# A change to a kernel

A Trainium2 kernel in Tile. Each change is traced through the code before it is run; then its result is given, and at the end why.

## The inputs

From the reference program:

~~~python
D_MODEL = 1024
BATCH = 1
SEQ = 256
DEPTH = 1
MEM_LEN = 256
POOL_WIDTH = D_MODEL // 2
POOL_WINDOWS = (2, 4, 8, 16)
POOL_GROUP = POOL_WIDTH // len(POOL_WINDOWS)
ATTN_WIDTH = D_MODEL - POOL_WIDTH
ATTN_HEAD_DIM = 64
ATTN_HEADS = ATTN_WIDTH // ATTN_HEAD_DIM
IN_WIDTH = POOL_WIDTH + 3 * ATTN_WIDTH
MOBA_BLOCK = 256
MOBA_TOPK = 3
Q_CHUNK = 16
XATTN_HEADS = 4
XATTN_HEAD_DIM = D_MODEL // XATTN_HEADS
D_FF = -(-8 * D_MODEL // (3 * 256)) * 256
DEEPNORM_ALPHA = (2.0 * DEPTH) ** 0.25
DEEPNORM_BETA = (8.0 * DEPTH) ** -0.25
LN_EPS = 1e-5
kernel_name = "hymba_pool_moba_deepnorm_layer"
_drawn_inputs = setup_inputs
def setup_inputs(seed: int = 0) -> dict:
    key = jax.random.key(seed)
    ks = jax.random.split(key, 20)
    f32 = jnp.float32
    nrm = lambda k, shape, s: jax.random.normal(k, shape, f32) * s
    L, D = DEPTH, D_MODEL
    return {
        "x": nrm(ks[0], (BATCH, SEQ, D), 1.0),
        "mem": nrm(ks[1], (BATCH, MEM_LEN, D), 1.0),
        "w_in": nrm(ks[2], (L, D, IN_WIDTH), D ** -0.5),
        "w_pool": nrm(ks[3], (L, len(POOL_WINDOWS), POOL_GROUP, POOL_GROUP), POOL_GROUP ** -0.5),
        "pool_scale": 1.0 + nrm(ks[4], (L, POOL_WIDTH), 0.02),
        "w_out": nrm(ks[5], (L, D, D), D ** -0.5 * DEEPNORM_BETA),
        "ln1_g": 1.0 + nrm(ks[6], (L, D), 0.02),
        "ln1_b": nrm(ks[7], (L, D), 0.02),
        "w_xq": nrm(ks[8], (L, D, D), D ** -0.5),
        "w_xkv": nrm(ks[9], (L, D, 2 * D), D ** -0.5),
        "w_xo": nrm(ks[10], (L, D, D), D ** -0.5 * DEEPNORM_BETA),
        "ln2_g": 1.0 + nrm(ks[11], (L, D), 0.02),
        "ln2_b": nrm(ks[12], (L, D), 0.02),
        "w_gate": nrm(ks[13], (L, D, D_FF), D ** -0.5),
        "w_up": nrm(ks[14], (L, D, D_FF), D ** -0.5),
        "w_down": nrm(ks[15], (L, D_FF, D), D_FF ** -0.5 * DEEPNORM_BETA),
        "ln3_g": 1.0 + nrm(ks[16], (L, D), 0.02),
        "ln3_b": nrm(ks[17], (L, D), 0.02),
    }
def setup_inputs(seed=0):
    import zlib
    import numpy as np
    out = dict(_drawn_inputs(seed))
    spreads = {}
    factors = {'pool_scale': 8.0,
     'ln1_b': 2.761,
     'ln2_g': 2.728,
     'ln2_b': 2.769,
     'ln3_g': 2.861,
     'ln3_b': 2.874}
    for name, (base, spread) in spreads.items():
        noise = np.random.default_rng([zlib.crc32(name.encode()), seed]).standard_normal(out[name].shape)
        drawn = base * np.exp(spread * noise) if base else spread * noise
        out[name] = __import__('jax').numpy.asarray(drawn.astype(out[name].dtype))
    for name, factor in factors.items():
        out[name] = (out[name] * factor).astype(out[name].dtype)
    return out
~~~

## The kernel

This version passes the check below. Parts that the changes do not touch are left out, as marked.

~~~python
from contextlib import ExitStack
import concourse.bass as bass
import concourse.tile as tile
from concourse import mybir
from concourse.masks import make_identity
from concourse._compat import with_exitstack
F32 = mybir.dt.float32
F32R = mybir.dt.float32r
AF = mybir.ActivationFunctionType
OP = mybir.AluOpType
AX = mybir.AxisListType
P = 128
D = 1024
S = 256
T = S // P
KD = D // P
CW = 256
HD = 64
XH = 4
DFF = 2816
FB = DFF // P
NFC = DFF // CW
WINDOWS = (2, 4, 8, 16)
PADW = 16
ALPHA = 2.0 ** 0.25
EPS = 1e-5
NEG = -3.0e38
RAW_BUFS, W_BUFS, LATE_BUFS = 7, 8, 1
A8_BUFS = 11
PR_BUFS = 6
BUSY = 7
MIXED = (2, 0)
CROSSED = (0,)
SINGLE = (2, 3, 6, 7)
DOWN = (1, 2, 3, 4, 5, 6, 7, 8, 10, 0, 9)
SUMMED = DOWN[:-2]
LAST = DOWN[-2:]
ALL = slice(None)
CUT = 640
def r32(t):
    return t.bitcast(F32)
class Stream:
    def __init__(self, nc, raw_pool, pool):
        self.nc, self.raw_pool, self.pool = nc, raw_pool, pool
        self.fourth, self.held_raw = {}, {}
        self.src, self.raws, self.tiles, self.homes = [], [], [], []
        self.loads, self.splits = {}, {}
        self.used, self.held = 0, True
        self.pace, self.asked = 1, 0
        self.cuts, self.casts = {}, {}
        self.homes_of, self.slots = {"ring": pool}, [[-1, "ring"] for _ in range(W_BUFS)]
        self.ahead, self.unsplit, self.apart = W_BUFS, [], False
    def add(self, src, parts=2):
        n = src.shape[1] // parts
        first = len(self.src)
        self.src += [src[:, i * n:(i + 1) * n, :] for i in range(parts)]
        return range(first, len(self.src))
    def add_fourth(self, src, of):
        number = len(self.src)
        self.src.append(src)
        self.fourth[number] = of
        self.held_raw[of] = number
        return number
    def before(self, number, load):
        self.loads.setdefault(number, []).append(load)
    def before_split(self, number, split):
        self.splits.setdefault(number, []).append(split)
    def fetch(self, upto, queue):
        while len(self.raws) < min(upto, len(self.src)):
# ... lines 70 to 75 left out
            else:
                raw = self.raw_pool.tile(self.shape(i), F32, tag="raw", name=f"w{i}r")
            if i in self.fourth:
                queue.dma_start(raw[:, 1:2, :], src)
            else:
                for s, q in self.cuts.get(i, [(slice(None), queue)]):
                    q.dma_start(raw[:, :, s], src[:, :, s])
            self.raws.append(raw)
    def shape(self, i):
        if i in self.fourth:
            i = self.fourth[i]
        return list(self.src[i].shape)
    def widen(self, kind, pool):
        self.homes_of[kind] = pool
        self.slots.append([-1, kind])
        self.ahead += 1
    def fetch_ahead(self):
        while len(self.raws) < len(self.src):
            i, done = len(self.raws), self.whole()
            waiting = [j for j in range(len(self.homes), i)
                       if self.held_raw.get(j, j) >= done]
            if len(waiting) >= RAW_BUFS:
                break
            self.fetch(i + 1, self.nc.sync)
    def narrow(self, kind):
        self.slots = [slot for slot in self.slots if slot[1] != kind]
        self.ahead -= 1
    def whole(self):
        return self.unsplit[0][0] if self.unsplit else len(self.tiles)
    def cast(self):
        nc, i = self.nc, len(self.tiles)
        for split in self.splits.pop(i, []):
            split()
        self.fetch(i + 1, nc.sync)
        raw = self.raws[i]
        slot = min(self.slots)
        slot[0], kind = i, slot[1]
        tags = [{"tag": "pair", "bufs": 3}] * 2 if kind == "spare" else [{"tag": "hi"}, {"tag": "lo"}]
        if kind == "last":
            _, n, width = shape = self.shape(i)
            both = self.homes_of[kind].tile([P, 2 * n, width], F32R, name=f"w{i}b", tag="a8")
            hi, lo = both[:, :n], both[:, n:]
        else:
            hi, lo = (self.homes_of[kind].tile(self.shape(i), F32R, name=f"w{i}{part}", **tag)
                      for part, tag in zip("hl", tags))
        for group in self.casts.get(i, [[slice(None)]]):
            for s in group:
                nc.scalar.copy(hi[:, :, s], raw[:, :, s])
            if i + 1 in self.fourth:
                self.fetch(i + 2, nc.sync)
                nxt = self.raws[i + 1]
                nc.vector.tensor_add(nxt[:, 0], self.raws[self.fourth[i + 1]][:, 0], nxt[:, 1])
            self.unsplit.append((i, hi, lo, slice(group[0].start, group[-1].stop)))
            if not self.apart:
                self.low()
        self.tiles.append((hi, lo))
        self.fetch_ahead()
    def low(self):
        if self.unsplit:
            i, hi, lo, s = self.unsplit.pop(0)
            self.nc.vector.tensor_sub(lo[:, :, s], self.raws[i][:, :, s], r32(hi[:, :, s]))
            self.fetch_ahead()
    def prepare(self, upto):
        while len(self.tiles) < min(upto, len(self.src)):
            self.cast()
        while self.whole() < min(upto, len(self.src)):
            self.low()
    def more(self, n=1):
        for _ in range(n):
            if len(self.tiles) < min(self.used + self.ahead, len(self.src)):
                self.cast()
    def next(self):
        if not self.held:
            self.prepare(min(self.used + self.ahead, len(self.tiles) + 1))
    def get(self, numbers, k):
        n = self.src[numbers[0]].shape[1]
        self.prepare(numbers[k // n] + 1)
        self.asked += 1
        if not self.held and self.asked % self.pace == 0:
            self.prepare(min(self.used + self.ahead, len(self.tiles) + 1))
        return self.parts_of(numbers, k)
    def parts_of(self, numbers, k):
        n = self.src[numbers[0]].shape[1]
        hi, lo = self.tiles[numbers[k // n]]
        return hi[:, k % n, :], lo[:, k % n, :]
    def rows(self, numbers):
        return sum(self.src[i].shape[1] for i in numbers)
    def done(self, numbers, k):
        n = self.src[numbers[0]].shape[1]
        if k % n == n - 1:
            self.used += 1
# ... lines 167 to 170 left out
):
    nc = tc.nc
    cp = ctx.enter_context(tc.tile_pool(name="const", bufs=1))
    dram = ctx.enter_context(tc.tile_pool(name="dram", bufs=1, space=bass.MemoryType.DRAM))
    rp = ctx.enter_context(tc.tile_pool(name="raw", bufs=RAW_BUFS, side="right"))
    wp = ctx.enter_context(tc.tile_pool(name="weights", bufs=W_BUFS))
    ap = ctx.enter_context(tc.tile_pool(name="acts", bufs=A8_BUFS))
    sp = ctx.enter_context(tc.tile_pool(name="small", bufs=3))
    pa = ctx.enter_context(tc.tile_pool(name="pacc", bufs=4, space=bass.MemoryType.PSUM))
    pb = ctx.enter_context(tc.tile_pool(name="pmisc", bufs=4, space=bass.MemoryType.PSUM))
    ctx.enter_context(tc.manual_schedule())
    early = ctx.enter_context(ExitStack())
    ep = early.enter_context(tc.tile_pool(name="early", bufs=1))
    def a8(name, dt=F32):
        return ap.tile([P, KD, S], dt, tag="a8", name=name)
    def bank(name):
        return pb.tile([P, 512], F32, tag="b", name=name)
    def accbank(name):
        return pa.tile([P, 512], F32, tag="acc", name=name)
    ws = Stream(nc, rp, wp)
    def cols(w, c):
        return ws.add(w[c])
    def rows(w, k0, c0, nk=1, width=D):
        return ws.add(w[k0 * P:(k0 + nk) * P, c0:c0 + width].rearrange("(k p) n -> p k n", p=P), 1)
    def block(w, at, shape):
        j, n = shape
        return w[at:at + P * j * n].rearrange("(p j n) -> p j n", p=P, j=j)
    c_qk = []
    for k in range(KD):
        if k < 3:
            first = [ws.add(block(w_qkv, (2 * k + j) * P * 512, (1, 512)), 1)[0] for j in range(2)]
            c_qk.append(range(first[0], first[1] + 1))
        else:
            c_qk.append(ws.add(block(w_qkv, k * P * 1024, (2, 512)), 1))
    c_v = [ws.add(block(w_qkv, (KD + i) * P * 1024, (2, 512)), 1) for i in range(KD // 2)]
    ws.cuts[0] = [(slice(0, 256), nc.scalar), (slice(256, 512), nc.scalar)]
    ws.casts[0] = [[slice(0, 128), slice(128, 256)], [slice(256, 512)]]
    c_u = [cols(w_u, c) for c in range(2)]
    c_xk = [cols(w_xk, c) for c in range(4)]
    mix_z = dram.tile([P, 2, len(MIXED), 512], F32, name="mix_z")
    mix_w = dram.tile([P, len(MIXED), 512], F32, name="mix_w")
# ... lines 212 to 216 left out
    for j in range(len(MIXED)):
        c_mix[j]["w"] = ws.add_fourth(mix_w[:, j:j + 1, :], c_mix[j]["y"])
    c_one = [rows(w_out, k, 0) for k in SINGLE]
    c_xv = [rows(w_xkv, k, D) for k in range(KD)]
    c_xq = [cols(w_xq, c) for c in range(4)]
    xo_z = dram.tile([P, 2, len(CROSSED), 512], F32, name="xo_z")
    xo_w = dram.tile([P, len(CROSSED), 512], F32, name="xo_w")
    c_xo = [{}]
    c_xo[0]["y"] = ws.add(w_xs[:, 0:2, 0, :], 1)[0]
    c_xo[0]["z"] = ws.add(xo_z[:, :, 0, :], 1)[0]
    c_xo[0]["o"] = ws.add(w_xs[:, 3, :, :], 1)[0]
    c_xo[0]["w"] = ws.add_fourth(xo_w[:, 0:1, :], c_xo[0]["y"])
    c_xone = [rows(w_xo, k, 0) for k in range(2 * len(CROSSED), KD)]
    c_gu = [ws.add(w_gu[c], 4) for c in range(NFC)]
    sum_z = dram.tile([P, 2, len(SUMMED), 512], F32, name="sum_z")
    sum_w = dram.tile([P, len(SUMMED), 512], F32, name="sum_w")
    c_dn = {}
    for j, c in enumerate(SUMMED):
        add = {"y": lambda: ws.add(w_sum[:, 0:2, j, :], 1)[0],
               "o": lambda: ws.add(w_sum[:, 3, j:min(j + 2, len(SUMMED)), :], 1)[0],
               "w": lambda: ws.add_fourth(sum_w[:, j:j + 1, :], c_dn[c]["y"]),
               "z": lambda: ws.add(sum_z[:, :, j, :], 1)[0]}
        c_dn[c] = {}
        for what in "ozyw" if c == SUMMED[-1] else "yowz" if j % 2 == 0 else "ywz":
            c_dn[c][what] = add[what]()
    for c in LAST:
        c_dn[c] = [ws.add(w_down[k * P:(k + 1) * P, :].rearrange("(k p) n -> p k n", p=P), 1)[0]
                   for k in (2 * c, 2 * c + 1)]
    xt = ap.tile([P, T, D], F32, tag="a8", name="xt")
    class Both:
        def __init__(self, name):
            self.tiles = [ap.tile([P, KD // 2, 2, S], F32R, tag="a8", name=f"{name}{i}") for i in range(2)]
        def parts(self, k, n, ts=ALL):
            t, j = self.tiles[k // 4], k % 4
            return t[:, j:j + n, 0, ts], t[:, j:j + n, 1, ts]
        def pair(self, k, ts=ALL):
            t, j = self.tiles[k // 4], k % 4
            return t[:, j, 0, ts], t[:, j, 1, ts]
        def both(self, k):
            return self.tiles[k // 4][:, k % 4].rearrange("p a s -> p (a s)")
    xT, mT = Both("xT"), Both("mT")
    def load_x():
        for t in range(T):
            nc.sync.dma_start(xt[:, t, :], x[t * P:(t + 1) * P, :])
    xr = a8("xr")
    home = [ap.tile([P, 4, 512], F32, tag="a8", name=f"wr{i}") for i in range(2)]
    ws.homes = [home[0][:, n:n + 1, :] for n in range(4)]
    ws.homes += [home[1][:, 0:1, :], home[1][:, 1:2, :], home[1][:, 2:4, :]]
    def load_xt(k, n=2):
        nc.sync.dma_start(xr[:, k:k + n, :], block(x_t, k * P * S, (n, S)))
    def split_xt(k, n=2):
        split(*xT.parts(k, n), xr[:, k:k + n, :])
    mr = []
    def load_mem():
        mr.append(a8("mr"))
        nc.sync.dma_start(mr[0], mem_t)
    def split_mem(k):
        split(*mT.parts(k, 4), mr[0][:, k:k + 4, :])
    pool_w = ep.tile([P, 4 * P + 4], F32, name="pool_w")
    psc = pool_w[:, 4 * P:]
    def load_pool():
        nc.sync.dma_start(pool_w, w_pool)
    gb, gbs = {}, {}
    def load_norm(tag, i, v):
        def load():
            if i not in gbs:
                gbs[i] = ap.tile([P, 2, D], F32, tag="a8", name=f"gb{i}")
            gb[tag, i] = gbs[i][:, "gb".index(tag), :]
            nc.sync.dma_start(gb[tag, i], v[None, :].to_broadcast([P, D]))
        return load
    ws.before(c_v[3][0], load_mem)
    for i in c_gu[1][:2]:
        ws.cuts[i] = [(slice(0, 256), nc.sync), (slice(256, 512), nc.sync)]
    ws.before(c_xk[1][0], load_pool)
    ws.before(c_mix[0]["y"], load_x)
    def begin_mix():
        nc.sync.dma_start(mix_z, w_mix[:, 1:3])
        nc.sync.dma_start(mix_w, w_mix[:, 1])
    def load_first():
        gbs[1] = ap.tile([P, 2, D], F32, tag="a8", name="gb1")
        nc.sync.dma_start(gbs[1], ln1[None, :, :].to_broadcast([P, 2, D]))
        gb["g", 1], gb["b", 1] = (gbs[1][:, i, :] for i in range(2))
    ws.before(c_xk[1][1], begin_mix)
    def begin_cross():
        nc.sync.dma_start(xo_z, w_xs[:, 1:3])
        nc.sync.dma_start(xo_w, w_xs[:, 1])
    turned = cp.tile([P, 2, KD], F32, name="turned")
# ... lines 304 to 310 left out
    THIRD = len(SUMMED) // 3
    def begin_sums(i):
        js = slice(i * THIRD, (i + 1) * THIRD)
        nc.sync.dma_start(sum_z[:, :, js], w_sum[:, 1:3, js])
    def begin_second(i):
        js = slice(i * THIRD, (i + 1) * THIRD)
        nc.sync.dma_start(sum_w[:, js], w_sum[:, 1, js])
    for i, c in enumerate((1, 2, 8)):
        ws.before(c_gu[c][0], lambda i=i: begin_sums(i))
        ws.before(c_gu[c][2], lambda i=i: begin_second(i))
    def add_to(dst, src):
        nc.gpsimd.dma_start(dst, src, accum_op=OP.add, max_dma_last_dim=8192)
    def add_quarters(i):
        js = slice(i * THIRD, (i + 1) * THIRD)
        add_to(sum_z[:, :, js], w_sum[:, 2:4, js])
        add_to(sum_w[:, js], sum_z[:, 1, js])
    ident = cp.tile([P, P], F32, name="ident")
    nc.vector.memset(ident, 0.0)
    make_identity(nc, ident, nomemset=True)
    ident_r = cp.tile([P, P], F32R, name="ident_r")
    nc.vector.tensor_copy(ident_r, ident)
    tri = ep.tile([P, S], F32, name="tri")
# ... lines 333 to 337 left out
    cnt = ep.tile([P, PADW], F32, name="cnt")
    nc.gpsimd.iota(cnt, pattern=[[1, PADW]], base=1, channel_multiplier=0,
                   allow_small_or_imprecise_dtypes=True)
    mhalf = cp.tile([P, 96], F32, name="mhalf")[:, 0:1]
    nc.vector.memset(mhalf, -0.5)
    upad = ep.tile([P, 4, PADW + S], F32, name="upad")
    nc.vector.memset(upad[:, :, :PADW], 0.0)
    fac = ep.tile([P, 4, PADW], F32, name="fac")
    def three(ps, w, y, start, stop, part=False):
        (wa, wb), (ya, yb) = w, y
        nc.tensor.matmul(ps, wa, ya, start=start, stop=False, skip_group_check=part)
        nc.tensor.matmul(ps, wa, yb, start=False, stop=False, skip_group_check=part)
        nc.tensor.matmul(ps, wb, ya, start=False, stop=stop, skip_group_check=part)
    def pair(hl, *ix):
        return hl[0][ix], hl[1][ix]
    def proj_both(pss, numbers, yT, group=KD):
        for k0 in range(0, KD, group):
# ... lines 355 to 360 left out
            for k in range(k0, k0 + group):
# ... lines 362 to 368 left out
                yield
    def proj_n(pss, numbers, yT, last=True):
        for k in range(KD):
            for t, ps in pss.items():
                three(ps, yT.pair(k, slice(t * P, (t + 1) * P)), ws.get(numbers, k), k == 0, k == KD - 1)
            if last:
                ws.done(numbers, k)
            yield
    def proj_rows(acc, chunks, get, pieces, first, last, free, again=False):
        last_k = sum(ws.rows(numbers) for numbers in chunks) - 1
        k0 = 0
        for numbers in chunks:
            nk = ws.rows(numbers)
            for t in sorted({piece[0] for piece in pieces}):
                for j in range(nk):
                    k = k0 + j
                    y = pair(get(k), ALL, slice(t * P, (t + 1) * P))
                    hi, lo = ws.get(numbers, j)
                    for piece in pieces:
                        if piece[0] == t:
                            s = slice(*piece[1:])
                            three(acc[piece], y, (hi[:, s], lo[:, s]), first and k == 0, last and k == last_k,
                                  again)
                    if free and t == pieces[-1][0]:
                        ws.done(numbers, j)
                    yield
            k0 += nk
    def run(gen, n=None):
        while n is None or n > 0:
            if next(gen, gen) is gen:
                return False
            n = None if n is None else n - 1
        return True
    def split(h, l, ps):
        nc.scalar.copy(h, ps)
        nc.vector.tensor_sub(l, ps, r32(h))
    def split_scaled(h, l, ps, scale):
        nc.scalar.mul(h, ps, scale)
        nc.vector.scalar_tensor_tensor(l, ps, scale, r32(h), op0=OP.mult, op1=OP.subtract)
    def transpose_tok(dst, tok, t, k0):
        ps = bank("tp")
        for k in range(4):
            nc.tensor.transpose(ps[:, k * P:(k + 1) * P], tok[:, (k0 + k) * P:(k0 + k + 1) * P], ident)
        ts = slice(t * P, (t + 1) * P)
        split(*dst.parts(k0, 4, ts), ps.rearrange("p (k t) -> p k t", k=4))
    def transpose_unit(dst, tok, t, k0):
        ps = bank("tp")
        for k in range(4):
            nc.tensor.transpose(ps[:, k * P:(k + 1) * P], tok[:, (k0 + k) * P:(k0 + k + 1) * P], ident)
        y = sp.tile([P, 4, P], F32, name="turn", tag="pr", bufs=PR_BUFS)
        for k in range(4):
            nc.scalar.activation(y[:, k, :], ps[:, k * P:(k + 1) * P], AF.Identity,
                                 bias=turned[:, 1, k0 + k:k0 + k + 1], scale=turned[:, 0, k0 + k:k0 + k + 1])
        hi, lo = dst.parts(k0, 4, slice(t * P, (t + 1) * P))
        nc.scalar.copy(hi, y)
        yield
        nc.vector.tensor_sub(lo, y, r32(hi))
    qkT = a8("qkT")
    qT, kT = qkT[:, 0:4, :], qkT[:, 4:8, :]
    def keep_busy(n):
        ps = bank("busy")
        spark = nc.const_aps.tensor(0.0, [P, P], F32)
        for _ in range(n):
            nc.tensor.matmul(ps[:, :P], spark, spark, start=True, stop=True)
    qk = [(accbank if i < 4 else bank)(f"pqk{i}") for i in range(8)]
    def keep_qk(i):
        dst, ps = qkT[:, i, :], qk[i]
        if i < 4:
            nc.scalar.mul(dst, ps[:, S:], HD ** -0.5)
            nc.vector.scalar_tensor_tensor(dst, ps[:, :S], HD ** -0.5, dst, op0=OP.mult, op1=OP.add)
        else:
            nc.scalar.copy(dst, ps[:, S:])
            nc.vector.tensor_add(dst, ps[:, :S], dst)
    def product_qk(k):
        x_hi, x_lo = xT.pair(k)
        first, last = k == 0, k == KD - 1
        def part(i):
            hl = ws.parts_of(c_qk[k], i // 4)
            return [w[:, i % 4 * P:(i % 4 + 1) * P] for w in hl]
        def high(i):
            nc.tensor.matmul(qk[i], part(i)[0], xT.both(k), start=first, stop=False, skip_group_check=True)
        def low(i):
            nc.tensor.matmul(qk[i][:, S:], part(i)[1], x_hi, start=False, stop=last, skip_group_check=True)
        def apart(two):
            for y, at in ((x_hi, slice(0, S)), (x_lo, slice(S, 2 * S))):
                for i in two:
                    nc.tensor.matmul(qk[i][:, at], part(i)[0], y, start=y is x_hi, stop=False, skip_group_check=True)
# ... lines 456 to 481 left out
        ws.before_split(c_qk[k][0], lambda k=k: split_xt(k))
# ... lines 483 to 499 left out
    ws.held = False
    for k in range(KD):
        ws.held = k >= 6
        product_qk(k)
    ws.held = False
    def exps(dst, src, mx, sign=1.0):
        sm = sp.tile([P, 2], F32, name="sm", bufs=6)
        for j in range(2):
            nc.scalar.activation(dst[:, j, :], src[:, j, :], AF.Exp, bias=mx[:, j:j + 1], scale=sign,
                                 accum_out=sm[:, j:j + 1])
        return sm
    def scaled(dst, sm):
        nc.vector.reciprocal(sm, sm)
        for j in range(2):
            nc.vector.tensor_scalar(dst[:, j, :], dst[:, j, :], sm[:, j:j + 1], None, op0=OP.mult)
    def negmax(src):
        mx = sp.tile([P, 2], F32, name="mx", bufs=6)
        nc.vector.tensor_reduce(mx, src, op=OP.max, axis=AX.X, negate=True)
        return mx
    probs = {}
    def scores(hq, t):
# ... lines 521 to 529 left out
        for j in range(2):
            pr = sp.tile([P, 2, S], F32, name="pr", bufs=PR_BUFS)[:, :, :w]
            mx = sp.tile([P, 2], F32, name="mx", bufs=6)
# ... lines 533 to 537 left out
        for pr, sm in todo:
            scaled(pr, sm)
    cT = ap.tile([P, 2, 4, S], F32R, tag="a8", name="cT")
    forms = ap.tile([P, len(MIXED), 8, P], F32, tag="a8", name="forms")
    pts, mixed = {}, {}
    def home_of(k):
        if k in SINGLE:
            return cT[:, 0, SINGLE.index(k), :], cT[:, 1, SINGLE.index(k), :]
        i, f = MIXED.index(k // 2), 2 * (k % 2)
        return forms[:, i, f:f + 2, :].rearrange("p t s -> p (t s)"), None
    def add_forms(q, eng=nc.vector):
        eng.tensor_sub(q[..., 4:6, :], q[..., 0:2, :], q[..., 1:4:2, :])
        eng.tensor_sub(q[..., 6, :], q[..., 5, :], q[..., 0, :])
        eng.tensor_add(q[..., 7, :], q[..., 2, :], q[..., 6, :])
    def mix_forms(i):
        t = ap.tile([P, 2, 8, P], F32R, tag="a8", name=f"mix{i}")
        mixed[i] = t[:, 0], t[:, 1]
        split(*mixed[i], forms[:, i])
    def probs_t(hp):
# ... lines 557 to 563 left out
        sb = sp.tile([P, 2, 512], F32, name="sb", tag="pair", bufs=3)
# ... lines 565 to 568 left out
    vt = sp.tile([P, T, 512], F32, name="vt", tag="pair", bufs=3)
    def attend(hp):
        s0, s1 = pts[hp]
        po = bank("po")
# ... lines 573 to 577 left out
        hi, lo = home_of(4 + hp)
# ... lines 579 to 583 left out
    def windows(c):
        cur, n = upad[:, 2 * c:2 * c + 2, :], 1
        for j, g in enumerate((2 * c, 2 * c + 1)):
            while n < WINDOWS[g]:
                nxt = ep.tile([P, 2, PADW + S], F32, name="win", bufs=4)
                nc.gpsimd.tensor_add(nxt[:, j:, 2 * n - 1:], cur[:, j:, 2 * n - 1:], cur[:, j:, n - 1:PADW + S - n])
                cur, n = nxt, 2 * n
            sums[g] = cur[:, j, :]
            nc.gpsimd.tensor_mul(sums[g][:, PADW:2 * PADW], sums[g][:, PADW:2 * PADW], fac[:, g, :])
    def pool_diff(g):
        pl = upad[:, g, PADW:]
        nc.vector.scalar_tensor_tensor(pl, sums[g][:, PADW:], 1.0 / WINDOWS[g], pl, op0=OP.mult, op1=OP.subtract)
    def mix_pool(g):
        pm = bank("pm")
        nc.tensor.matmul(pm[:, :S], pool_w[:, g * P:(g + 1) * P], upad[:, g, PADW:], start=True, stop=True)
        hi, lo = home_of(g)
        nc.scalar.activation(hi, pm[:, :S], AF.Copy, bias=0.0, scale=psc[:, g:g + 1])
        if lo is not None:
            nc.vector.scalar_tensor_tensor(lo, pm[:, :S], psc[:, g:g + 1], r32(hi),
                                           op0=OP.mult, op1=OP.subtract)
    def do_v():
        pieces = [(t, 0, 512) for t in range(T)]
        acc = {piece: accbank("pv") for piece in pieces}
        yield from proj_rows(acc, c_v, xT.pair, pieces, True, True, True)
        for piece in pieces:
            nc.scalar.copy(vt[:, piece[0], :], acc[piece])
    def do_u():
        for c in range(2):
            pss = [accbank("pu") for _ in range(2)]
            yield from proj_both(pss, c_u[c], xT)
            for f, ps in enumerate(pss):
                y = upad[:, 2 * c + f, PADW:]
                nc.scalar.copy(y, ps[:, S:])
                nc.vector.tensor_add(y, ps[:, :S], y)
            windows(c)
            if c == 0:
                add_to(mix_w, mix_z[:, 1])
    xkT = (a8("xkTh", F32R), a8("xkTl", F32R))
    def split_both(hi, lo, left, pss):
        for f, ps in enumerate(pss):
            nc.scalar.copy(hi[:, f], ps[:, :S])
        for f, ps in enumerate(pss):
            nc.vector.tensor_sub(left[:, f], ps[:, :S], r32(hi[:, f]))
        for f, ps in enumerate(pss):
            nc.vector.tensor_add(lo[:, f], ps[:, S:], left[:, f])
    def do_xk():
        for c in range(4):
            pss = [accbank("pxk") for _ in range(2)]
            yield from proj_both(pss, c_xk[c], mT, KD if c else 4)
            left = sp.tile([P, 2, S], F32, name="xkl", tag="pr", bufs=PR_BUFS)
            split_both(*[y[:, 2 * c:2 * c + 2, :] for y in xkT], left, pss)
    v, u, xk = do_v(), do_u(), do_xk()
    ws.pace = 3
# ... lines 637 to 657 left out
    ws.held = True
# ... lines 659 to 661 left out
    ws.held = False
# ... lines 663 to 669 left out
    ws.pace = 2
# ... lines 671 to 679 left out
    ws.pace = 1
    early.close()
    late = ctx.enter_context(tc.tile_pool(name="late", bufs=LATE_BUFS))
    rows_of = {}
    class Norm:
        def __init__(self, i, t, tok, dst=None):
            self.i, self.tok = i, tok
            if i not in rows_of:
                rows_of[i] = ap.tile([P, T, D], F32, tag="a8", name=f"r{i}")
            self.r = rows_of[i][:, t, :]
            self.dst = self.r if dst is None else dst
            self.st = sp.tile([P, 4, 6], F32, name="st")
            self.n = 0
        def add(self, c0, c1, acc):
            self.sum(c0, c1, acc)
            self.measure(c0, c1)
        def sum(self, c0, c1, acc):
            s = slice(c0, c1)
            nc.vector.scalar_tensor_tensor(self.r[:, s], self.tok[:, s], ALPHA, acc, op0=OP.mult, op1=OP.add)
        def measure(self, c0, c1, src=None):
            nc.vector.bn_stats(self.st[:, self.n, :], self.r[:, c0:c1] if src is None else src)
            if self.n == 0:
                squares = self.st[:, 0, 2:3]
                nc.vector.tensor_scalar(squares, squares, EPS * D, None, op0=OP.add)
            self.n += 1
        def stats(self):
            self.mv = sp.tile([P, 2], F32, name="mv")
            nc.vector.bn_aggr(self.mv, self.st[:, :self.n, :])
            self.rs = sp.tile([P, 1], F32, name="rs")
            nc.gpsimd.tensor_tensor(self.rs, self.mv[:, 1:2], mhalf, op=OP.pow)
        def centre(self, c0, c1, src=None):
            s = slice(c0, c1)
            r = self.r[:, s]
            nc.vector.scalar_tensor_tensor(r, r if src is None else src, self.mv[:, 0:1], gb["g", self.i][:, s],
                                           op0=OP.subtract, op1=OP.mult)
        def scale(self, c0, c1):
            s = slice(c0, c1)
            nc.vector.scalar_tensor_tensor(self.dst[:, s], self.r[:, s], self.rs, gb["b", self.i][:, s],
                                           op0=OP.mult, op1=OP.add)
        def scale_rows(self, c0, c1):
            s = slice(c0, c1)
            nc.scalar.activation(self.dst[:, s], self.r[:, s], AF.Copy, bias=0.0, scale=self.rs)
        def add_bias(self, c0, c1):
            s = slice(c0, c1)
            nc.gpsimd.tensor_add(self.dst[:, s], self.dst[:, s], gb["b", self.i][:, s])
        def unit(self):
            for c0, c1 in HALVES:
                s = slice(c0, c1)
                nc.vector.tensor_scalar(self.r[:, s], self.r[:, s], self.mv[:, 0:1], self.rs,
                                        op0=OP.subtract, op1=OP.mult)
        def vectors(self):
            for c0, c1 in HALVES:
                s = slice(c0, c1)
                nc.vector.tensor_mul(self.r[:, s], self.r[:, s], gb["g", self.i][:, s])
                yield
                nc.vector.tensor_add(self.r[:, s], self.r[:, s], gb["b", self.i][:, s])
                yield
        def finish(self):
            self.stats()
            for half in HALVES:
                self.centre(*half)
            for half in HALVES:
                self.scale(*half)
    HALVES = ((0, 512), (512, D))
    PIECES = tuple((t, *half) for t in range(T) for half in HALVES)
    def until(gen):
        for got in gen:
            if got is not None:
                return got
    h1 = ap.tile([P, T, D], F32, tag="a8", name="h1")
    PLAN = {"y": ((0, 2, 2), (1, 3, 7)), "z": ((1, 5, 5), (0, 7, 4)), "w": ((0, 4, 3), (1, 6, 6))}
    mm = {n: accbank(f"m{n}") for n in (2, 3, 1, 6)}
    mm |= {n: bank(f"m{n}") for n in (5, 7, 4, 0)}
    def seven(m, numbers, forms, ahead=True):
        for what, j in (("y", 0), ("z", 0), ("y", 1), ("z", 1), ("o", 0), ("w", 0), ("w", 1)):
            for half, of, n, form in ([(0, 0, 1, 0), (1, 1, 1, 0)] if what == "o" else
# ... lines 756 to 766 left out
    class Shared:
        def __init__(self, norms, m):
            self.norms, self.m = norms, m
            self.sums = [sp.tile([P, 512], F32, name=name, tag="pr", bufs=PR_BUFS) for name in ("m1", "u2", "u3")]
        def residual(self, t, half, y):
            norm, s = self.norms[t], slice(*half)
            nc.vector.scalar_tensor_tensor(norm.r[:, s], norm.tok[:, s], ALPHA, y, op0=OP.mult, op1=OP.add)
        def combine(self, *rows):
            for _ in self.parts(*rows):
                pass
        def parts(self, *rows):
            m, (m1, u2, u3) = self.m, self.sums
            lower, upper = HALVES
            if 0 in rows:
                nc.scalar.copy(m1, m[1])
                self.residual(0, lower, m[1])
                nc.vector.tensor_add(u2, m[6], m1)
                self.residual(0, upper, m[5])
            if 1 in rows:
                nc.vector.tensor_add(u3, m[7], u2)
            yield
            if 1 in rows:
                self.residual(1, upper, m[5])
            for t in rows:
                r = self.norms[t].r[:, slice(*upper)]
                nc.vector.tensor_sub(r, r, (u2, u3)[t])
            if 1 in rows:
                self.residual(1, lower, u3)
    def add(norm, c0, c1, acc):
        nc.vector.tensor_add(norm.r[:, c0:c1], acc, norm.r[:, c0:c1])
    def ones(m, numbers, get, ahead=True):
        if ahead:
            ws.prepare(ws.used + ws.ahead)
        ws.held = True
        for piece, n in zip(PIECES, (2, 3, 4, 0)):
            yield from proj_rows({piece: m[n]}, numbers, get, [piece], n == 0, True, piece == PIECES[-1], True)
            yield piece, m[n]
# ... lines 804 to 808 left out
    for t, norm in enumerate(norms):
        shared.combine(t)
        for half in HALVES:
            add(norm, *half, until(mix)[1])
            norm.measure(*half)
        if t == 0:
# ... lines 815 to 817 left out
            for half in HALVES:
                norm.scale_rows(*half)
            add_to(xo_z, w_xs[:, 2:4])
            norm.add_bias(0, D)
            add_to(xo_w, xo_z[:, 1])
    run(mix)
    ws.held = False
    for _ in range(2):
        ws.next()
    norm.finish()
    h1T = Both("h1T")
    xv = [ap.tile([P, T, D], F32R, tag="a8", name=f"xv{i}") for i in range(2)]
    def do_xv():
        acc = {piece: accbank("xv") for piece in PIECES}
        yield from proj_rows(acc, c_xv, mT.pair,
                             PIECES, True, True, True)
        for t, c0, c1 in PIECES:
            split(xv[0][:, t, c0:c1], xv[1][:, t, c0:c1], acc[t, c0, c1])
    gv = do_xv()
    run(gv, 8)
    for t in range(T):
        for k0 in (0, 4):
            transpose_tok(h1T, h1[:, t, :], t, k0)
            run(gv, 2)
    run(gv)
    crossed, formed = {}, {}
    others = [ap.tile([P, 2, 4, S], F32R, tag="a8", name="others")]
    xqT, xpr, xpt = {}, {}, {}
    def do_xq(h):
        pss = [(bank if h == 0 else accbank)("pxq") for _ in range(2)]
        yield from proj_both(pss, c_xq[h], h1T)
        xqT[h] = hi, lo = [sp.tile([P, 2, S], F32R, name=f"xq{i}", tag="pr", bufs=PR_BUFS) for i in range(2)]
        left = sp.tile([P, 2, S], F32, name="xql", tag="pr", bufs=PR_BUFS)
        for f, ps in enumerate(pss):
            nc.scalar.mul(hi[:, f], ps[:, :S], 256 ** -0.5)
            nc.vector.scalar_tensor_tensor(left[:, f], ps[:, :S], 256 ** -0.5, r32(hi[:, f]),
                                           op0=OP.mult, op1=OP.subtract)
            nc.vector.scalar_tensor_tensor(lo[:, f], ps[:, S:], 256 ** -0.5, left[:, f],
                                           op0=OP.mult, op1=OP.add)
    def xscores(h, home=None):
        ps = (home or bank("xs")).rearrange("p (t s) -> p t s", t=2)
        q_hi, q_lo = xqT[h]
        order = [(t, kk, q_hi, k) for t in range(T) for kk in range(2) for k in xkT]
        order += [(t, kk, q_lo, xkT[0]) for t in range(T) for kk in range(2)]
        for n, (t, kk, q, k) in enumerate(order):
            nc.tensor.matmul(ps[:, t, :], q[:, kk, t * P:(t + 1) * P], k[:, 2 * h + kk], start=n == 0,
                             stop=q is q_lo and kk == 1, skip_group_check=True)
        pr = sp.tile([P, 2, S], F32, name="xpr", tag="pr", bufs=PR_BUFS)
        xpr[h] = pr, exps(pr, ps, negmax(ps))
    def xscaled(h):
        pr, sm = xpr[h]
        scaled(pr, sm)
        xpr[h] = pr
    def xprobs_t(h, home=None):
        pp = (home or bank("xpt")).rearrange("p (s t) -> p s t", s=2)
        for s in range(2):
            for t in range(T):
                nc.tensor.transpose(pp[:, s, t * P:(t + 1) * P], xpr[h][:, t, s * P:(s + 1) * P], ident)
        st = sp.tile([P, 2, 2, S], F32R, name="xst", tag="pair", bufs=3)
        xpt[h] = st[:, 0], st[:, 1]
        split(*xpt[h], pp)
    def xattend(h, home=None):
        po = (home or bank("xo")).rearrange("p (d t) -> p d t", d=2)
        for dd in range(2):
            for s in range(2):
                c = h * 256 + dd * P
                three(po[:, dd, :], pair(xv, ALL, s, slice(c, c + P)), pair(xpt[h], ALL, s), s == 0, s == 1)
        if h in CROSSED:
            q = sp.tile([P, 8, P], F32, name="xforms", tag="pair", bufs=3)
            nc.scalar.copy(q[:, 0:4].rearrange("p (d t) s -> p d (t s)", d=2), po)
            add_forms(q)
            t = ap.tile([P, 2, 8, P], F32R, tag="a8", name=f"cross{h}")
            crossed[h] = t[:, 0], t[:, 1]
            formed[h] = q
            return
        if h == 3:
            others.append(sp.tile([P, 2, 2, S], F32R, name="other", tag="pair", bufs=3))
        t, j = others[-1], 2 * (h - 1) % 4
        split(t[:, 0, j:j + 2, :], t[:, 1, j:j + 2, :], po)
    ws.widen("late", late)
    ws.widen("last", late)
    xq = [do_xq(h) for h in range(XH)]
    run(xq[0], 6)
    ws.held = True
    run(xq[0])
    ws.apart = True
    def more(n=1):
        for _ in range(n):
            ws.more()
            ws.low()
    more()
    run(xq[1], 7)
    ws.more()
    xscores(0)
    ws.low()
    xscaled(0)
    run(xq[1])
    run(xq[2], 3)
    xprobs_t(0)
    more()
    run(xq[2], 4)
    ws.more()
    xscores(1)
    ws.low()
    xscaled(1)
    run(xq[2])
    xattend(0)
    run(xq[3], 3)
    xprobs_t(1)
    split(*crossed[0], formed[0])
    more()
    run(xq[3], 4)
    ws.more()
    xscores(2)
    ws.low()
    xscaled(2)
    more()
    run(xq[3], 5)
    xattend(1)
    run(xq[3])
    homes = [bank(f"x{i}") for i in range(4)]
    xm = {n: accbank(f"x{n}") for n in (2, 3, 5, 7)} | {1: homes[3], 4: homes[2], 6: homes[0], 0: homes[1]}
    def shared_product(what, at):
        number = c_xo[0][what]
        ws.prepare(number + 1)
        hi, lo = ws.tiles[number]
        for half, n, form in at:
            three(xm[n], pair(crossed[0], ALL, form), (hi[:, half], lo[:, half]), True, True, True)
        ws.used += 1
    def other(k):
        return others[k == 4 or k == 5][:, 0, k % 4], others[k == 4 or k == 5][:, 1, k % 4]
    def first_rows(k, *pieces):
        return proj_rows({p: xm[2 + PIECES.index(p)] for p in pieces}, [c_xone[k]], lambda _: other(k), pieces,
                         False, True, False, True)
    h2T = Both("h2T")
    h2 = ap.tile([P, T, D], F32, tag="a8", name="r2")
    rows_of[2] = h2
    norms = [Norm(2, t, h1[:, t, :]) for t in range(T)]
    shared = Shared(norms, xm)
    shared_product("y", PLAN["y"])
    xprobs_t(2, homes[0])
    more()
    shared_product("z", PLAN["z"])
    more()
    run(first_rows(0, *PIECES[:2]))
    ws.more()
    xscores(3, homes[1])
    ws.low()
    ws.more()
    xscaled(3)
    ws.low()
    run(first_rows(1, *PIECES[:2]))
    xattend(2, homes[2])
    shared_product("o", [(0, 1, 0)])
    shared_product("w", PLAN["w"][1:])
    ws.used -= 1
    ws.more()
    xprobs_t(3, homes[1])
    ws.low()
    run(first_rows(2, *PIECES[:2]))
    shared_product("w", PLAN["w"][:1])
    first = shared.parts(0)
    next(first)
    xattend(3, homes[1])
    run(first)
    run(first_rows(3, *PIECES[:2]))
    more()
    warm = sp.tile([P, 40], F32, name="warm", bufs=1)[:, 0:1]
    nc.scalar.activation(warm, mhalf, AF.Silu, bias=0.0, scale=1.0)
    norm, second = norms[0], shared.parts(1)
    for piece in PIECES[:2]:
        for k in (4, 5):
            run(first_rows(k, piece))
        add(norm, *piece[1:], xm[2 + PIECES.index(piece)])
        norm.measure(*piece[1:])
    norm.stats()
    next(second)
    norm.unit()
    def last_rows():
        for piece, n in zip(PIECES[2:], (4, 0)):
            yield from proj_rows({piece: xm[n]}, c_xone, other, [piece], n == 0, True, piece == PIECES[-1], True)
            yield piece, xm[n]
    xo = last_rows()
    norm = norms[1]
    run(second)
    add(norm, *HALVES[0], until(xo)[1])
    norm.measure(*HALVES[0])
# ... lines 1005 to 1007 left out
    upper = transpose_unit(h2T, h2[:, 0, :], 0, 4)
    next(upper)
    add(norm, *HALVES[1], until(xo)[1])
    run(upper)
    norm.measure(*HALVES[1])
    norm.stats()
    for half in HALVES:
        norm.centre(*half)
        norm.scale(*half)
    run(xo)
    ws.apart = False
    gT, shared = {}, []
    def gated_parts(c):
        if c in SUMMED:
            t = (late if c == 8 else ap).tile([P, 2, 8, P], F32R, tag="a8", name=f"g{c}")
            gT[c] = t[:, 0], t[:, 1]
            return
        if not shared:
            shared.append(ap.tile([P, 2, 8, P], F32R, tag="a8", name="go"))
        j = LAST.index(c)
        gT[c] = tuple(shared[0][:, n, 4 * j:4 * j + 4] for n in range(2))
    def gated_pair(c, k, t):
        return pair(gT[c], ALL, 2 * k + t)
    sg0 = sp.tile([P, T, CW], F32, name="sg", tag="pr", bufs=PR_BUFS)
    def gated_row(t, ps):
        sg = sg0[:, t, :]
        nc.scalar.activation(sg, ps[:, :CW], AF.Silu, bias=0.0, scale=1.0)
        nc.vector.tensor_mul(sg, sg, ps[:, CW:])
    def gated_t():
        pt = bank("pgt").rearrange("p (f t) -> p f t", f=2)
        for t in range(T):
            for f in range(2):
                nc.tensor.transpose(pt[:, f, t * P:(t + 1) * P], sg0[:, t, f * P:(f + 1) * P], ident)
        gated_parts(0)
        split(gT[0][0], gT[0][1], pt.rearrange("p f (t s) -> p (f t) s", t=T))
    class Gated:
        def __init__(self, c, pss):
            self.c, self.pss = c, pss
            self.forms = sp.tile([P, 8, P], F32, name="sq", tag="pair", bufs=3)
            gate = self.forms[:, 0:4].rearrange("p (f t) s -> p f (t s)", f=2)
            self.sums = [gate, sp.tile([P, 2, S], F32, name="sg", tag="pr", bufs=PR_BUFS)]
        def add(self):
            for i, y in enumerate(self.sums):
                for f in range(2):
                    ps = self.pss[2 * i + f]
                    nc.scalar.copy(y[:, f, :], ps[:, S:])
                    nc.vector.tensor_add(y[:, f, :], ps[:, :S], y[:, f, :])
        def multiply(self):
            gate, up = self.sums
            nc.scalar.activation(gate, gate, AF.Silu, bias=0.0, scale=1.0)
            nc.vector.tensor_mul(gate, gate, up)
        def split(self):
            gated_parts(self.c)
            hi, lo = gT[self.c]
            q, n = self.forms, 4
            if self.c in SUMMED:
                n = 8
                add_forms(q)
            split(hi[:, :n], lo[:, :n], q[:, :n])
    first = [bank("pg") for t in range(T)]
    gu0 = proj_n({0: first[0]}, c_gu[0], h2T, False)
    run(gu0, 7)
    transpose_tok(h2T, h2[:, 1, :], 1, 0)
    run(gu0)
    ws.narrow("last")
    ws.ahead -= 1
    gated_row(0, first[0])
    transpose_tok(h2T, h2[:, 1, :], 1, 4)
    ws.held = False
    run(proj_n({1: first[1]}, c_gu[0], h2T))
    gated_row(1, first[1])
    left, later = None, norms[0].vectors()
    for c in range(1, NFC):
        pss = [(accbank if c % 2 else bank)("pg") for _ in range(4)]
        if c == 3:
            ws.ahead += 1
            ws.widen("spare", sp)
            for i in range(2):
                add_quarters(i)
# ... lines 1087 to 1093 left out
        if left:
            left.split()
            run(later, 2)
        else:
# ... lines 1098 to 1105 left out
        ws.held = False
    ws.next()
    def store(t, y, c0, c1, queue=nc.sync):
        queue.dma_start(out[t * P:(t + 1) * P, c0:c1], y[:, c0:c1])
    m = {n: accbank(f"m{n}") for n in (1, 2, 3, 5)}
    m |= {n: bank(f"m{n}") for n in (7, 6, 4, 0)}
    begun = set()
    def into(n, y, w, cols=ALL, ps=None):
        three((m[n] if ps is None else ps)[:, cols], y, w, n not in begun, True, True)
        begun.add(n)
# ... lines 1116 to 1122 left out
        for what in order:
# ... lines 1124 to 1131 left out
    QUARTERS = {2: (0, 0, 512), 3: (0, 512, D), 4: (1, 0, 512), 0: (1, 512, D)}
# ... lines 1133 to 1151 left out
    def down():
        for c in SUMMED:
            yield from summed(c)
# ... lines 1155 to 1162 left out
    rest = [sp.tile([P, CW], F32R, name=f"rest{i}", tag="pr", bufs=PR_BUFS) for i in range(2)]
# ... lines 1164 to 1166 left out
    for half in HALVES:
# ... lines 1168 to 1171 left out
    for half in HALVES:
        norm.centre(*half)
    for half in HALVES:
# ... lines 1175 to 1188 left out
    diag = sp.tile([P, P], F32, name="diag", tag="pr", bufs=PR_BUFS)
    nc.scalar.activation(diag, ident, AF.Copy, bias=0.0, scale=norm.rs)
# ... lines 1191 to 1200 left out
_INS = ["x", "x_t", "mem_t", "w_qkv", "w_u", "w_pool", "w_out", "w_mix", "ln1", "w_xq", "w_xk",
        "w_xkv", "w_xo", "w_xs", "ln2_g", "ln2_b", "ln2_t", "w_gu", "w_down", "w_sum", "ln3_g", "ln3_b"]
def kernel(**inputs):
# ... lines 1204 to 1209 left out
    def transposed(a):
        return a.reshape(S, KD, P).transpose(2, 1, 0)
    def chunks(w):
        return w.reshape(KD, P, -1, CW).transpose(2, 1, 0, 3)
    given["w_pool"] = np.concatenate([given["w_pool"].transpose(1, 0, 2).reshape(P, 4 * P),
                                      given["pool_scale"].reshape(4, P).T], axis=1)
    def blocks(a, groups):
        a = a.reshape(-1, P, a.shape[1])
        return np.concatenate([a[g].transpose(1, 0, 2).ravel() for g in groups])
# ... lines 1219 to 1228 left out
    def quarters(w, which):
        w = w.reshape(-1, 2, P, 2, 512)[list(which)]
        return np.stack([w[:, i, :, j].transpose(1, 0, 2) for i, j in ((1, 0), (1, 1), (0, 1), (0, 0))], axis=1)
    given["w_sum"], given["w_mix"] = quarters(given["w_down"], SUMMED), quarters(given["w_out"], MIXED)
    given["w_xs"] = quarters(given["w_xo"], CROSSED)
    for name in _INS:
        a = np.ascontiguousarray(given[name])
        arrays[f"in_{name}"] = a
        args.append(nc.dram_tensor(f"in_{name}", a.shape, mybir.dt.from_np(a.dtype), kind="ExternalInput").ap())
    args.append(nc.dram_tensor("out_0", (S, D), F32, kind="ExternalOutput").ap())
# ... lines 1239 to 1243 left out
~~~

## The check

Each version is built for the chip and then run in the instruction-level simulator with its race detector on. The run must end, and the outputs must be finite and agree with the reference within bounds. A version can fail by a data race, a semaphore race, a deadlock, NaN or inf, wrong values, a read of memory that it has not written, or a refusal by the build. The simulator fills memory that was never written with NaN and refuses most reads of bytes that still belong to an earlier tile. Tile gives a tile its slot at its first write; tiles of one tag take their slots in the order in which the code first writes them, while other ready work may be reordered; a deadlock over slots is found when the kernel is built.

## Change 1, to the kernel above

~~~diff
--- before.py
+++ after.py
@@ -30,7 +30,7 @@
 PR_BUFS = 6
 BUSY = 7
 MIXED = (2, 0)
-CROSSED = (0,)
+CROSSED = (0, 1)
 SINGLE = (2, 3, 6, 7)
 DOWN = (1, 2, 3, 4, 5, 6, 7, 8, 10, 0, 9)
 SUMMED = DOWN[:-2]
@@ -111,7 +111,7 @@
         slot = min(self.slots)
         slot[0], kind = i, slot[1]
         tags = [{"tag": "pair", "bufs": 3}] * 2 if kind == "spare" else [{"tag": "hi"}, {"tag": "lo"}]
-        if kind == "last":
+        if kind in ("last", "acts"):
             _, n, width = shape = self.shape(i)
             both = self.homes_of[kind].tile([P, 2 * n, width], F32R, name=f"w{i}b", tag="a8")
             hi, lo = both[:, :n], both[:, n:]
@@ -221,11 +221,15 @@
     c_xq = [cols(w_xq, c) for c in range(4)]
     xo_z = dram.tile([P, 2, len(CROSSED), 512], F32, name="xo_z")
     xo_w = dram.tile([P, len(CROSSED), 512], F32, name="xo_w")
-    c_xo = [{}]
+    c_xo = [{}, {}]
     c_xo[0]["y"] = ws.add(w_xs[:, 0:2, 0, :], 1)[0]
-    c_xo[0]["z"] = ws.add(xo_z[:, :, 0, :], 1)[0]
     c_xo[0]["o"] = ws.add(w_xs[:, 3, :, :], 1)[0]
-    c_xo[0]["w"] = ws.add_fourth(xo_w[:, 0:1, :], c_xo[0]["y"])
+    c_xo[1]["y"] = ws.add(w_xs[:, 0:2, 1, :], 1)[0]
+    for j in range(2):
+        c_xo[j]["z"] = ws.add(xo_z[:, :, j, :], 1)[0]
+    for j in range(2):
+        c_xo[j]["w"] = ws.add_fourth(xo_w[:, j:j + 1, :], c_xo[j]["y"])
+    c_xo[1]["o"] = c_xo[0]["o"]
     c_xone = [rows(w_xo, k, 0) for k in range(2 * len(CROSSED), KD)]
     c_gu = [ws.add(w_gu[c], 4) for c in range(NFC)]
     sum_z = dram.tile([P, 2, len(SUMMED), 512], F32, name="sum_z")
@@ -841,7 +845,7 @@
             run(gv, 2)
     run(gv)
     crossed, formed = {}, {}
-    others = [ap.tile([P, 2, 4, S], F32R, tag="a8", name="others")]
+    others = ap.tile([P, 2, 4, S], F32R, tag="a8", name="others")
     xqT, xpr, xpt = {}, {}, {}
     def do_xq(h):
         pss = [(bank if h == 0 else accbank)("pxq") for _ in range(2)]
@@ -866,7 +870,9 @@
         xpr[h] = pr, exps(pr, ps, negmax(ps))
     def xscaled(h):
         pr, sm = xpr[h]
-        scaled(pr, sm)
+        nc.vector.reciprocal(sm, sm)
+        for t in range(T):
+            nc.scalar.activation(pr[:, t, :], pr[:, t, :], AF.Copy, bias=0.0, scale=sm[:, t:t + 1])
         xpr[h] = pr
     def xprobs_t(h, home=None):
         pp = (home or bank("xpt")).rearrange("p (s t) -> p s t", s=2)
@@ -890,10 +896,8 @@
             crossed[h] = t[:, 0], t[:, 1]
             formed[h] = q
             return
-        if h == 3:
-            others.append(sp.tile([P, 2, 2, S], F32R, name="other", tag="pair", bufs=3))
-        t, j = others[-1], 2 * (h - 1) % 4
-        split(t[:, 0, j:j + 2, :], t[:, 1, j:j + 2, :], po)
+        j = 2 * (h - len(CROSSED))
+        split(others[:, 0, j:j + 2, :], others[:, 1, j:j + 2, :], po)
     ws.widen("late", late)
     ws.widen("last", late)
     xq = [do_xq(h) for h in range(XH)]
@@ -937,15 +941,14 @@
     run(xq[3])
     homes = [bank(f"x{i}") for i in range(4)]
     xm = {n: accbank(f"x{n}") for n in (2, 3, 5, 7)} | {1: homes[3], 4: homes[2], 6: homes[0], 0: homes[1]}
-    def shared_product(what, at):
-        number = c_xo[0][what]
+    def products(j, what, at):
+        number = c_xo[j][what]
         ws.prepare(number + 1)
         hi, lo = ws.tiles[number]
         for half, n, form in at:
-            three(xm[n], pair(crossed[0], ALL, form), (hi[:, half], lo[:, half]), True, True, True)
-        ws.used += 1
+            three(xm[n], pair(crossed[j], ALL, form), (hi[:, half], lo[:, half]), j == 0, True, True)
     def other(k):
-        return others[k == 4 or k == 5][:, 0, k % 4], others[k == 4 or k == 5][:, 1, k % 4]
+        return others[:, 0, k], others[:, 1, k]
     def first_rows(k, *pieces):
         return proj_rows({p: xm[2 + PIECES.index(p)] for p in pieces}, [c_xone[k]], lambda _: other(k), pieces,
                          False, True, False, True)
@@ -954,46 +957,49 @@
     rows_of[2] = h2
     norms = [Norm(2, t, h1[:, t, :]) for t in range(T)]
     shared = Shared(norms, xm)
-    shared_product("y", PLAN["y"])
+    ws.widen("acts", ap)
+    ws.widen("acts", ap)
+    products(0, "y", PLAN["y"])
+    ws.used += 1
+    products(0, "o", [(0, 1, 0)])
     xprobs_t(2, homes[0])
     more()
-    shared_product("z", PLAN["z"])
+    products(0, "z", PLAN["z"][:1])
+    split(*crossed[1], formed[1])
+    xscores(3, homes[1])
+    xscaled(3)
     more()
-    run(first_rows(0, *PIECES[:2]))
-    ws.more()
-    xscores(3, homes[1])
-    ws.low()
-    ws.more()
-    xscaled(3)
-    ws.low()
-    run(first_rows(1, *PIECES[:2]))
+    products(1, "y", PLAN["y"])
+    products(1, "o", [(1, 1, 0)])
+    ws.used += 2
+    products(1, "z", PLAN["z"][:1])
     xattend(2, homes[2])
-    shared_product("o", [(0, 1, 0)])
-    shared_product("w", PLAN["w"][1:])
-    ws.used -= 1
-    ws.more()
     xprobs_t(3, homes[1])
-    ws.low()
-    run(first_rows(2, *PIECES[:2]))
-    shared_product("w", PLAN["w"][:1])
+    for j in range(2):
+        products(j, "w", PLAN["w"][1:])
     first = shared.parts(0)
     next(first)
     xattend(3, homes[1])
     run(first)
-    run(first_rows(3, *PIECES[:2]))
+    more()
+    for k in range(2):
+        run(first_rows(k, *PIECES[:2]))
     more()
     warm = sp.tile([P, 40], F32, name="warm", bufs=1)[:, 0:1]
     nc.scalar.activation(warm, mhalf, AF.Silu, bias=0.0, scale=1.0)
     norm, second = norms[0], shared.parts(1)
     for piece in PIECES[:2]:
-        for k in (4, 5):
+        for k in (2, 3):
             run(first_rows(k, piece))
         add(norm, *piece[1:], xm[2 + PIECES.index(piece)])
         norm.measure(*piece[1:])
     norm.stats()
-    next(second)
     norm.unit()
     def last_rows():
+        for j in range(2):
+            for what, at in (("z", PLAN["z"][1:]), ("w", PLAN["w"][:1])):
+                products(j, what, at)
+        ws.used += 4
         for piece, n in zip(PIECES[2:], (4, 0)):
             yield from proj_rows({piece: xm[n]}, c_xone, other, [piece], n == 0, True, piece == PIECES[-1], True)
             yield piece, xm[n]
@@ -1070,6 +1076,8 @@
     transpose_tok(h2T, h2[:, 1, :], 1, 0)
     run(gu0)
     ws.narrow("last")
+    ws.narrow("acts")
+    ws.ahead -= 1
     ws.ahead -= 1
     gated_row(0, first[0])
     transpose_tok(h2T, h2[:, 1, :], 1, 4)
~~~

### Trace

1. The diff, hunk by hunk.
 - `CROSSED = (0, 1)`: `xo_z`, `xo_w`, the host `w_xs` and the range of `c_xone` follow it.
 - `kind in ("last", "acts")`: weight pairs may go into the `a8` tag of `ap`.
 - `c_xo`: stream order becomes y0, o, y1, z0, z1, w0, w1; `o` is shared.
 - `others`: one `a8` tile; the `other` tile of tag `pair` goes.
 - `xscaled`: the multiply moves to `nc.scalar`.
 - `xattend`: index `2 * (h - len(CROSSED))`.
 - `products(j, what, at)`: start is `j == 0`, and `ws.used` is counted by hand.
 - Main sequence: two `acts` slots, reordered products, `next(second)` removed, four products moved into `last_rows`.
 - `ws.narrow("acts")` and one more `ws.ahead -= 1`.

2. Shapes under `CROSSED = (0, 1)`. `quarters` gives `w_xs` as [P, 4, 2, 512]. `xo_z` is [P, 2, 2, 512] and is loaded from `w_xs[:, 1:3]`, which matches; `add_to(xo_z, w_xs[:, 2:4])` matches too. `o` is `w_xs[:, 3, :, :]`, [P, 2, 512]: half 0 serves j = 0 and half 1 serves j = 1, as `[(0, 1, 0)]` and `[(1, 1, 0)]` use it. `c_xone` has k = 4..7, four rows. These agree.

3. `others`. With h = 2, j = 0; with h = 3, j = 2. `other(k)` reads k = 0..3, so rows 4..7 of `w_xo` meet heads 2 and 3. `first_rows` takes k = 0, 1 and later 2, 3, all after `xattend(3)`. Written before read.

4. Raw buffers for the fourths. Does y0 stay in its raw slot until w0 is summed? Casting z1 finds w0 next, calls `self.fetch(i + 2, nc.sync)` and adds `raws[y0][:, 0]` to `nxt[:, 1]`; casting w0 does the same for w1 with y1. From y0 to w0 is six raws, and y0 to w1 is seven, with `RAW_BUFS` at 7; y0 is free once w0 is summed. No circular wait appears in the printed lines; part of `fetch` is left out.

5. Weight slots. Slots are 8 ring, one late, one last, two acts: 12, and `ahead` is also 12. `used` rises by 1 after y0 and by 2 after o and y1, so z0, z1, w0, w1 and the four `c_xone` rows, eight in all, stay within 12. An acts tile for [P, 2, 512] or [P, 1, 1024] is 8192 bytes, the size of an `a8` slot. Afterwards `last_rows` adds 4 and `proj_rows` releases the rows. The counts fit.

6. `a8` occupancy. Is 11 exceeded? After `xq[3]`, `h1T` has no further reader. Live are `xkT` (2), `xv` (2), `h1`, two crossed tiles, `others`, up to two acts weights: 10. `h2` is first written at `next(first)`, after `xscores(3)` was the last reader of `xkT`. `h2T` comes after `xattend(3)`, the last reader of `xv`. Whether a norm tile is also live depends on left-out loads, so the sum leaves little margin but gives no proven cycle.

7. Tag `pair`, three slots: xst0, xforms0, xst1, xforms1, xst2, xst3. xforms1 takes xst0's slot after `xattend(0)`; xst2 takes xforms0's after `split(*crossed[0], formed[0])`; xst3 takes xst1's after `xattend(1)`. Each release precedes its need.

8. `xscaled` on ScalarE: `AF.Copy` with a [P, 1] `scale` and immediate bias, operands in SBUF. The Trainium skill's ScalarE page allows a per-partition pointer for scale. Legal; Tile places the wait on the reciprocal.

9. PSUM banks. `PLAN` entries are (half, n, form). By hand:
 - y writes xm[2] and xm[3]; `z[:1]` writes xm[5]; `z[1:]` writes xm[7]; `w[1:]` writes xm[6]; `w[:1]` writes xm[4]; o writes xm[1].
 - xm[6] is `homes[0]`, used by `xprobs_t(2, homes[0])` before the w products. xm[1] is `homes[3]`, borrowed by none of the printed calls here. xm[4] is `homes[2]`, borrowed by `xattend(2)` earlier.
 - j = 0 starts each bank and j = 1 adds in the same columns.
 For row 0, `shared.parts(0)` reads m[1], m[6] and m[5]. Both j of all three are issued before `next(first)`. Row 0 closes.

10. Row 1. Its first stage is `nc.vector.tensor_add(u3, m[7], u2)`. Who writes xm[7] before it? Formerly `shared_product("z", PLAN["z"])` did, long before. Now the only product into n = 7 is `("z", PLAN["z"][1:])`, inside `last_rows`. `first_rows` writes only `xm[2 + PIECES.index(p)]` for the first two pieces, that is xm[2] and xm[3].

11. When does the body of `last_rows` run? It contains `yield from`, so it is a generator, and `xo = last_rows()` emits nothing. The unchanged lines that follow are, in order:
 - `xo = last_rows()`
 - `norm = norms[1]`
 - `run(second)`
 - `add(norm, *HALVES[0], until(xo)[1])`
 `run(second)` loops `next(gen, gen)` until exhaustion. With `next(second)` removed, `second` starts here: the first trip emits `u3 = m[7] + u2`, the second emits the residuals of row 1 and `residual(1, lower, u3)`. Only the fourth line advances `xo` and emits the matmuls into xm[7] and xm[4].

12. Does anything give xm[7] contents earlier? It is `accbank("x7")`, a fresh tile of tag `acc`. No printed line between its creation and `run(second)` writes it. Could Tile move the later matmul ahead of the add? Dependencies follow the traced order: the add is traced first, so the later matmul would be a write after that read. The add therefore reads a tile with no write: its bank bytes are either unwritten or still those of an earlier `acc` tile, such as a `pxq` accumulator. This is certain on every schedule.

13. Remaining places. xm[4] and xm[0] are read only after `until(xo)`: n = 4 is started by `w[:1]` with j = 0 and added to with start False; n = 0 starts with `n == 0`. These are sound. `narrow("acts")` removes both acts slots, and the two `ahead -= 1` of which one is new, with one inside each `narrow`, take off four: the late slot's neighbours remain consistent enough that no overrun is shown.

14. Weighing. The tight `a8` count is only a possibility. The read of xm[7] ahead of its first matmul is fixed by generator order. Had it passed as data, row 1 would also be wrong, but the unwritten read is met first. The forecast is a refused read of PSUM that the tile has not written.

Verdict before the run: it reads memory that it has not written, or goes out of bounds (chance of passing: 4 in 100).

### Result

The version read memory that it had not written, or went out of bounds.

~~~text
RuntimeError: Attempt to read data for psum tensor x7_1813 (id: 86) accessed memory that's potentially conflicting with
  - pxq_1699 (line 189, id: 75)
~~~

## Trying a fix

Steps 10 to 12 found it: tensor `x7_1813` is `xm[7]`, read by `run(second)` while its bytes still belong to `pxq_1699`, made by `accbank` on line 189. A repair must issue both `z[1:]` products before `run(second)`; advancing `xo` once suffices.

~~~diff
--- before.py
+++ after.py
@@ -1005,4 +1005,5 @@
             yield piece, xm[n]
     xo = last_rows()
+    next(xo)
     norm = norms[1]
     run(second)
~~~

The first advance of `xo` issues all four products and the first row's matmuls into `xm[4]`, then stops at a `None` yield, which `until` skips. `xm[7]` is therefore written before `u3` reads it, and the order of the matmuls stays the same. No tile or slot is added. The remaining risk is a fault hidden so far: the 11 `a8` slots with two acts weights, or a left-out line that touches the weight slots. Chance of passing: 84 in 100.

The patched version passed the check.

The pass confirms the cause: with `next(xo)` in front of `run(second)`, both products into `xm[7]` are traced before `u3` reads them. The patch cures the fault and takes back nothing of the change, since the products stay in `last_rows`. No further place of this kind shows in the printed lines. The run also met none of the slot faults that the forecast feared; the patched version was not run on a chip.

## Why change 1 failed

The rule is the check's own: most reads of bytes that still belong to an earlier tile are refused, and this read of `x7_1813` was. The order comes from the code. Before the change `shared_product("z", PLAN["z"])` wrote banks 5 and 7 long before `next(second)`.

A chip would compute wrong values (not run): by the Trainium skill's PSUM page, bytes that no matmul has written since keep their old data and stay readable, so `u3`, and with it both halves of row 1, would take a stale projection.

The trace in hindsight. The forecast was right. Steps 10 to 12 decided it and hold.

Step 13 is false in "xm[4] and xm[0] are read only after `until(xo)`": `xm[4]` is `homes[2]`, read by the `split` in `xattend(2, homes[2])`, and `xm[0]` is `homes[1]`, read in `xscores(3, homes[1])`, `xprobs_t(3, homes[1])` and `xattend(3, homes[1])`, all earlier.

Steps 4 and 6 rested partly on left-out lines. The patched version keeps the tight `a8` arrangement of step 6 and the raw and slot counts, so its pass settles those doubts for the check.

To carry over. When matmuls are moved into a Python generator, find the advance that reaches each of them and check that every read of their results is traced after it, including reads in other generators such as `shared.parts(1)`. Earlier reads of the same tile are sound where they want earlier contents that were written, as in the borrowed `homes[1]` and `homes[2]`.
